# A change to a kernel

A Trainium2 kernel in raw Bass. Each change is traced through the code before it is run; then its result is given, and at the end why.

## The inputs

From the reference program:

~~~python
D_MODEL = 1024
BATCH = 1
SEQ = 512
DEPTH = 4
CTX_LEN = 256
GRID_W = 64
N_MIXERS = 3
EPS = 1e-6
GDN_HEAD_DIM = 128
GDN_QK_HEADS = D_MODEL // GDN_HEAD_DIM
GDN_V_HEADS = 2 * GDN_QK_HEADS
GDN_KEY_DIM = GDN_QK_HEADS * GDN_HEAD_DIM
GDN_VAL_DIM = GDN_V_HEADS * GDN_HEAD_DIM
GDN_CONV_DIM = 2 * GDN_KEY_DIM + GDN_VAL_DIM
GDN_IN_DIM = GDN_CONV_DIM + GDN_VAL_DIM + 4 * GDN_V_HEADS
GDN_CONV_WIDTH = 4
GDN_CHUNK = 64
LRU_WIDTH = D_MODEL
LRU_BLOCKS = 8
LRU_BLOCK = LRU_WIDTH // LRU_BLOCKS
LRU_CONV_WIDTH = 4
LRU_C = 8.0
ATT_HEAD_DIM = 64
ATT_Q_HEADS = D_MODEL // ATT_HEAD_DIM
ATT_KV_HEADS = ATT_Q_HEADS // 4
ATT_GROUP = ATT_Q_HEADS // ATT_KV_HEADS
ATT_Q_DIM = ATT_Q_HEADS * ATT_HEAD_DIM
ATT_KV_DIM = ATT_KV_HEADS * ATT_HEAD_DIM
ATT_IN_DIM = 2 * ATT_Q_DIM + 2 * ATT_KV_DIM
ATT_WINDOW = 128
ATT_BLOCK = 128
ROPE_BASE = 10000.0
N_GDN_LAYERS = (DEPTH + 2) // 3
N_LRU_LAYERS = (DEPTH + 1) // 3
N_ATT_LAYERS = DEPTH // 3
~~~

The reference program's inputs, by name, type and shape:

~~~text
x: float32 [1, 512, 1024]
c: float32 [1, 1024]
ctx: float32 [1, 256, 1024]
c_ctx: float32 [1024]
ada_w: float32 [4, 1024, 3072]
ada_b: float32 [4, 3072]
norm_pre: float32 [4, 1024]
norm_post: float32 [4, 1024]
gdn_w_in: float32 [2, 1024, 6208]
gdn_conv_w: float32 [2, 4, 4096]
gdn_a_log: float32 [2, 2, 16]
gdn_dt_bias: float32 [2, 2, 16]
gdn_g_norm: float32 [2, 128]
gdn_w_out: float32 [2, 2048, 1024]
lru_w_in: float32 [1, 1024, 2048]
lru_conv_w: float32 [1, 4, 1024]
lru_conv_b: float32 [1, 1024]
lru_w_ra: float32 [1, 2, 8, 128, 128]
lru_b_ra: float32 [1, 2, 1024]
lru_w_ri: float32 [1, 2, 8, 128, 128]
lru_b_ri: float32 [1, 2, 1024]
lru_lam: float32 [1, 2, 1024]
lru_w_out: float32 [1, 1024, 1024]
att_w_in: float32 [1, 1024, 2560]
att_sinks: float32 [1, 16]
att_w_out: float32 [1, 1024, 1024]
~~~

## The kernel

This version passes the check below. Parts that the changes do not touch are left out, as marked.

~~~python
from contextlib import ExitStack
import numpy as np
import concourse.bass as bass
from concourse import mybir
F32 = mybir.dt.float32
U32 = mybir.dt.uint32
BF16 = mybir.dt.bfloat16
ACT = mybir.ActivationFunctionType
ALU = mybir.AluOpType
AX = mybir.AxisListType
ds = bass.ds
D = 1024
P = 128
KD = D // P
SEQ, CTX = 512, 256
T = CTX + SEQ
NT = T // P
CT = CTX // P
DEPTH = 4
EPS = 1e-6
PARTS = ((0, CTX), (CTX, T))
GH = 8
# ... lines 23 to 25 left out
AKV, AGRP, AHD, WIN = 4, 4, 64, 128
ROPE_BASE, GRID_W = 10000.0, 64
LNEXP = "natural_log_exp_and_others"
# ... lines 29 to 61 left out
    def __init__(self, env, name, per=1, step=1, loops=1):
# ... lines 63 to 67 left out
        self.sem, self.base = entry
        self.per, self.step, self.n = per, step, 0
        entry[1] += loops * per * step
    def at(self, h, k=None):
        k = self.per if k is None else k
        return h * (self.per * self.step) + (self.base + k * self.step)
# ... lines 74 to 76 left out
def hold(env, eng):
    eng.sem_inc(env.held, 1)
# ... lines 79 to 83 left out
def build(nc, a):
    ctx = ExitStack()
    with ctx:
        env = Env()
        env.raised = []
        env.nc, env.ctx, env.a, env.counted = nc, ctx, a, {}
        env.lead, env.tail_load = {}, {}
        sb = lambda n, s, d=F32: ctx.enter_context(nc.sbuf_tensor(n, s, d))
        env.cst = sb("cst", [P, CST_W])
        env.mask = sb("mask", [P, MASK_W], U32)
        env.vec = sb("vec", [P, 5, P])
        env.mod = sb("mod", [P, DEPTH, 24, 2])
        env.amul = sb("amul", [P, DEPTH, KD, 2])
        env.gmul = sb("gmul", [P, DEPTH, KD, 2])
        env.stat = sb("stat", [P, 8, 16])
        env.epsc = sb("epsc", [P, 4])
        env.identb = sb("identb", [P, P], BF16)
        env.x = sb("x", [P, NT, D])
        env.hT = sb("hT", [P, KD, T])
        env.W = sb("W", [P, 6, KD, P])
        arena_bytes = (nc.sbuf_bytes_remaining() if callable(nc.sbuf_bytes_remaining) else nc.sbuf_bytes_remaining) - 256
        arena_bytes = arena_bytes // 64 * 64
        env.arena_w = arena_bytes // 4
        env.arena = sb("arena", [P, env.arena_w])
        env.ps = ctx.enter_context(nc.psum_tensor("ps", [P, 8, 512], F32))
        env.ident, env.ones, env.upper, env.lower, env.cap_f, env.cap_b, env.perm = (
            env.cst[:, i * P:(i + 1) * P] for i in range(7))
        env.cos, env.sin = (env.cst[:, 7 * P + i * SEQ:7 * P + (i + 1) * SEQ] for i in range(2))
        env.band = env.cst[:, 7 * P + 2 * SEQ:]
        env.m4 = env.mask[:].rearrange("p (two l c) -> p two l c", two=2, l=LEVELS)
        env.held = ctx.enter_context(nc.semaphore("held"))
        env.bar = ctx.enter_context(nc.semaphore("phase_done"))
        phases = [start_phase(env), ada_norm_phase(env)]
        gdn_i = 0
        for l in range(LAYERS_RUN):
# ... lines 119 to 121 left out
            elif l % 3 == 1:
# ... lines 123 to 156 left out
def carve(env, specs):
    o, out = 0, {}
    for name, shape, *count in specs:
        n = int(np.prod(shape))
        views = []
        for _ in range(count[0] if count else 1):
# ... lines 163 to 165 left out
            elif len(shape) == 3:
# ... lines 167 to 172 left out
def flat(ap):
    return ap.rearrange("p a b -> p (a b)")
# ... lines 175 to 179 left out
    env.ada_wsem = [Sig(env, f"ada_w{i}", 1, 16, DEPTH) for i in range(ADA_CHUNKS)]
# ... lines 181 to 237 left out
ADA_ARENA = [("w", (ADA_CHUNKS, KD, 512)), ("cc", (KD, 32)), ("part", (2, 512)), ("sel", (2,)), ("rows", (5, P)), ("junk", (2, D))]
# ... lines 239 to 241 left out
def ada_norm_phase(env):
# ... lines 243 to 259 left out
    def sync(sp):
        with sp.Fori(0, DEPTH - 1) as h:
            for c in range(NCH):
                sp.wait_ge(used.sem, used.at(h, c + 1))
                hold(env, sp)
                ada_load(env, sp, v, wsem, ds(h + 1, 1), c)
        sp.wait_ge(tr.sem, tr.at(0))
    def tensor(pe):
# ... lines 268 to 276 left out
        with pe.Fori(0, DEPTH) as h:
            for c in range(NCH + 1):
# ... lines 279 to 286 left out
                if c >= 1:
# ... lines 288 to 290 left out
                    for m in range(4):
                        mm = pe.matmul(env.ps[:, 2 + i, 2 * m:2 * m + 2], v.part[:, i, m * P:(m + 1) * P], v.sel,
                                       start=True, stop=True)
                    mm.then_inc(summed.sem, 1)
    def scalar(act):
# ... lines 296 to 304 left out
        def layers(lo, hi):
            with act.Fori(lo, hi) as h:
                for c in range(NCH):
                    act.wait_ge(used.sem, used.at(h, c + 1))
                    act.wait_ge(summed.sem, summed.at(h, c + 1 - 2))
                    act.copy(v.part[:, c % 2], env.ps[:, c % 2, :]).then_inc(kept.sem, 1)
# ... lines 311 to 383 left out
class Seq:
    def __init__(self, env, name, keys, step=1, inner=None):
# ... lines 386 to 391 left out
        self.sem, self.base, self.step, self.n = entry[0], entry[1], step, 0
# ... lines 393 to 395 left out
    def at(self, *key):
        if key not in self.place:
            assert key[0] not in self.units, (self.name, key)
            return self.base
        return self.base + self.step * (self.place[key] + 1)
    def up(self, *key):
        assert self.keys[self.n] == key, (self.name, self.keys[self.n], key)
        self.n += 1
# ... lines 404 to 411 stand in the diff
COST = {"0": (1,) * 8, "1": (2,) * 8, "G": (0.52,) * 3, "t": (0.26,) * 3, "k": (0.26,) * 3}
def fill_plan(last):
    plan, done, uses, before, last_in = {}, {}, [], {}, {}
    bank = 6
    for n in range(-2, GU + 1):
        unit, tile = 0 <= n + 1 < GU, n < 2 * GH - 2
        fresh = unit and n >= 0
        short = last and n % 2 == 1
        steps = []
        def add(use, b, lo=0, hi=None):
# ... lines 422 to 429 left out
        wide = ["V0", "V1"] * fresh + ["Z0"] * (fresh and not last)
        order += (["o1"] if last else ["o0", "o1"]) * (0 <= n - 1 < GU)
        order += wide
        if n == -2:
            order = ["X0", "X1", "V0", "V1"] + ["Z0"] * (not last) + ["Z1", "x0", "x1"]
        for use in order:
# ... lines 436 to 438 left out
        at = 0
        for use in normed:
# ... lines 441 to 448 left out
        for i, use in enumerate(small):
# ... lines 450 to 456 left out
        evenly = sum(step[3] for step in steps if step[0][0] != "t") - sum(FILL[:2])
        share = max(evenly / sum(FILL[2:]), 0.5) + 0.001
        spent, goal, at = 0.0, 0.0, 0
        for p in range(POS):
            goal += 99 if p >= POS - 2 else FILL[p] if p < 2 else FILL[p] * share
# ... lines 462 to 473 left out
def gdn_phase(env, l, j):
    a = env.a
    last = l == DEPTH - 1
    LO = CTX if last else 0
    w_in = a["gdn_w_in"][j]
    NEG, KDEC, DCH, COL = range(4)
# ... lines 480 to 491 stand in the diff
    U = range(GU)
    SLOTS = range(-2, GU + 1)
    TILES = range(-2, 2 * GH - 2)
    BOTH = range(2)
    seq = lambda name, keys, step=1: Seq(env, "gdn_" + name, keys, step)
# ... lines 497 to 505 left out
    wx = seq("w_x", [(n,) for n in TILES], 16)
    wv = seq("w_v", [(m,) for m in U], 16)
    wz = seq("w_z", [(m,) for m in U], 16)
    gl = seq("g_row", [(m, d) for m in U for d in BOTH], 16)
    gcap = seq("g_capped", [(m, d) for m in U for d in BOTH])
    garg = seq("g_arg", [(m, d) for m in U for d in BOTH])
    gexp = seq("g_exp", [(m, d) for m in U for d in BOTH])
    eg = seq("eg", [(m, d) for m in U for d in BOTH], 16)
    st = seq("st", [(m,) for m in U], 16)
    ad = Seq(env, "gdn_fill_done", uses, inner=range(GU - 2))
    aev = Seq(env, "gdn_fill_kept", uses, inner=range(GU - 2))
# ... lines 517 to 523 stand in the diff
    inm = seq("inm", [(m, lv, d, k) for m in U for lv in range(LEVELS) for d in BOTH for k in "mt"])
    rf = seq("rf", [(m, k, d) for m in U for k in ("r0", "t1", "t2", "t3") for d in BOTH])
    rev = seq("rev", [(m, i, d) for m in U for i in range(3) for d in BOTH])
    xlo = seq("xlo", [(m, d) for m in U for d in BOTH])
    m1 = seq("m1", [(m, d) for m in U for d in BOTH])
    mtf = seq("mtf", [(m, d) for m in U for d in BOTH])
    qkd = seq("qkd", [(m, d) for m in U for d in BOTH])
    qdd = seq("qdd", [(m, d) for m in U for d in BOTH])
    convx = seq("convx", [(n, i) for n in TILES for i in range(4)])
    convv = seq("convv", [(m, i) for m in U for i in range(4)])
    sx = seq("silu_x", [(n, i) for n in TILES for i in range(1 if last and n % 2 else 0, 2)])
    sv = seq("silu_v", [(m, i) for m in U for i in range(2)])
    sqx = seq("sqx", [(n,) for n in TILES])
    xrs = seq("x_rs", [(n,) for n in TILES])
    nrm = seq("nrm", [(n,) for n in TILES])
    kkn = seq("kkn", [(h,) for h in range(GH)])
# ... lines 540 to 543 left out
    out_at = lambda s: not last or s >= CT
    rve = seq("rve", [(m, s, d, k) for m in U for s in range(NT) for d in BOTH for k in "kv" if (s < NT - 1 if k == "k" else out_at(s))])
    ro = seq("ro", [(m, s, d) for m in U for s in range(NT) for d in BOTH])
# ... lines 547 to 553 left out
    g_tail = [flat(t)[:, i * 256:(i + 1) * 256] for t in v.NAT + v.MF + [v.KK] for i in range(3)]
# ... lines 555 to 565 left out
    def sc_col(kind, c, m, d):
        return v.table[:, (kind * NT + c) * 2 + d, m:m + 1]
# ... lines 568 to 571 left out
    def halves(t):
        return t.rearrange("p (i c) n -> p i (c n)", i=2)
    def cols(c):
        return slice(c * P, (c + 1) * P)
    def padcols(c):
        o = PAD_AT[0] + c * P if c < CT else PAD_AT[1] + (c - CT) * P
# ... lines 578 to 585 stand in the diff
        return -2 if n == -1 else n
    def q_from(n):
        return CTX if last and n % 2 else 0
    first_x = flat(v.OT)[:, 0:D].rearrange("p (k n) -> p k n", k=KD) if l else env.W[:, 0]
    def load_first(sp):
        sp.dma_start(first_x, w_in.rearrange("(k p) n -> p k n", p=P)[:, :, KC_:KC_ + P]).then_inc(*wx.up(-2))
    if l:
        env.lead[l] = (load_first, first_x, wx.sem, wx.at(-2), before[-2, "X1"][0])
# ... lines 594 to 600 left out
    def sync(sp):
        wk = w_in.rearrange("(k p) n -> p k n", p=P)
        def load_x(n):
            h = (n + 2) // 2
            c = (KC_ if n % 2 == 0 else QC) + h * P
            sp.dma_start(env.W[:, 0], wk[:, :, c:c + P]).then_inc(*wx.up(n))
        def load_v(m):
            sp.dma_start(env.W[:, 1], wk[:, :, VC + m * P:VC + (m + 1) * P]).then_inc(*wv.up(m))
        def load_z(m):
# ... lines 610 to 616 stand in the diff
                sp.dma_start(env.W[:, k % 3].rearrange("p a b -> p (a b)"), w_tail[:, k]).then_inc(*tw[k % 3].up(k, "w"))
                sp.dma_start(g_tail[k], a["scratch"][k][:, CTX:CTX + 256]).then_inc(*tw[k % 3].up(k, "g"))
        if l:
            ahead(sp)
        sp.wait_ge(t_set.sem, t_set.at("zero"))
        column = lambda t, d: a[t][j, d:d + 1].rearrange("o n -> n o")
# ... lines 623 to 628 left out
        for d in BOTH:
            sp.dma_start(a["sums"][d], R2[32 * d:32 * d + 16]).then_inc(*t_row.up(d, 0))
            sp.dma_start(a["rows"][d], R5[32 * d:32 * d + 16]).then_inc(*t_row.up(d, 1))
        sp.wait_ge(t_row.sem, t_row.at(1, 1))
        load_g(0)
        for n in SLOTS:
            m = n + 1
            if 0 <= m < GU:
                sp.wait_ge(ro.sem, ro.at(m - 2, NT - 1, 1))
# ... lines 638 to 646 stand in the diff
            if n == GU - 1:
                load_tail(3, 6)
            if n - 1 in U:
                sp.wait_ge(og.sem, og.at(n - 1, 1))
                sp.dma_start(a["scratch"][n - 1][:, LO:T], v.OT[:, (n - 1) % 2, LO:T]).then_inc(*st.up(n - 1))
            if 0 <= m and m + 1 < GU:
# ... lines 653 to 656 left out
            if n == GU - 2:
                sp.wait_ge(st.sem, st.at(n - 1))
                sp.wait_ge(ad.sem, ad.at(n, "Z1"))
                sp.wait_ge(rf.sem, rf.at(m, "t1", 1))
                load_tail(0, 3)
            if n == GU - 1:
                load_tail(6, GU - 2)
                sp.wait_ge(st.sem, st.at(GU - 2))
                load_tail(GU - 2, TAIL_K)
                env.tail_load[l](sp)
        sp.wait_ge(st.sem, st.at(GU - 1))
    def tensor(pe):
        ps = env.ps
        def table(p):
# ... lines 671 to 675 left out
            if p == 5:
                pe.wait_ge(t_dve.sem, t_dve.at("tok1"))
                pe.wait_ge(t_set.sem, t_set.at("hot1"))
                for d in BOTH:
                    mm = pe.matmul(ps[:, 4 + d, 0:NT * 16], hot[:, d], tokT[:, :, 32 * d:32 * d + 16], start=True, stop=True)
# ... lines 681 to 684 left out
        def fill(n, use, i, steps):
            m, part = max(n + 1, 0), int(use[1])
            b, prev = before[n, use]
            t0, t1 = PARTS[part % 2]
            starts = i == 0 or (use == "G0" and q_from(n) and i == CT)
            if starts and prev:
                pe.wait_ge(aev.sem, aev.at(*prev))
            if use[0] in "XVZ":
                slot = "XVZ".index(use[0])
                if i == 0 and (part == 0 or q_from(n) and use[0] == "X" or last and use[0] == "Z"):
# ... lines 695 to 700 left out
            elif use[0] in "ox":
# ... lines 702 to 706 left out
            else:
                c = 3 * part + i
# ... lines 709 to 713 left out
                elif use[0] == "k":
# ... lines 715 to 721 left out
        def forward(lo, hi):
            for k, t, i in tail[lo:hi]:
                if t == 0 and i == 0:
                    pe.wait_ge(tw[k % 3].sem, tw[k % 3].at(k, "g"))
                if k == 0:
                    pe.wait_ge(mtf.sem, mtf.at(GU - 1, t))
# ... lines 728 to 732 left out
        def levels(m, p, sides=BOTH):
# ... lines 734 to 744 left out
            elif p < 15 and p % 2:
                lv = (p - 1) // 2
                s = 1 << lv
                for d in BOTH:
                    pe.wait_ge(inm.sem, inm.at(m, lv - 1, d, "t"))
                    mcol = half_cols(Mb[d], s, d)
# ... lines 751 to 754 left out
            elif p < 15:
# ... lines 756 to 767 left out
            elif p == 15:
                for d in BOTH:
                    pe.wait_ge(inm.sem, inm.at(m, LEVELS - 1, d, "t"))
                    pe.wait_ge(nlo.sem, nlo.at(m, d, "low"))
                    for c in range(NT):
                        for i, part in enumerate((NATb[d][:, c], v.NLOb[d][:, c], NLLb[d][:, c], v.nidb)):
                            pe.matmul(unit(d, c), part, Mb[d][:, c], start=(i == 0), stop=False)
                        mm = pe.matmul(unit(d, c), env.identb[:], env.identb[:], start=False, stop=True)
                    mm.then_inc(*rf.up(m, "r0", d))
            elif p == 16:
                for d in BOTH:
# ... lines 779 to 782 left out
                    mm.then_inc(*rf.up(m, "t1", d))
            elif p == 17:
                for d in BOTH:
                    pe.wait_ge(rev.sem, rev.at(m, 1, d))
                    pe.wait_ge(m1.sem, m1.at(m, d))
                    for c in range(NT):
                        mm = pe.matmul(unit(d, c), Xb[d][:, c], Mb[d][:, c], start=False, stop=True, skip_group_check=True)
                    mm.then_inc(*rf.up(m, "t2", d))
            else:
                for d in sides:
# ... lines 793 to 795 left out
                    mm.then_inc(*rf.up(m, "t3", d))
        def scan(m, p):
            s = p // 3 if p != 1 else 0
            for d in BOTH:
# ... lines 800 to 804 left out
                elif p % 3 == 1:
# ... lines 806 to 811 left out
                    pe.matmul(ps[:, 4 + d, P:2 * P], MT[d][:, c], v.R[:, d] if s else v.vtok[:, c],
                              start=True, stop=True).then_inc(*rv.up(m, s, d))
                else:
# ... lines 815 to 818 left out
                        mm = pe.matmul(ps[:, 4 + d, 2 * P:3 * P], v.ktok[:, c], v.VK[:, d], start=True, stop=True)
                    if not out_at(s):
                        mm.then_inc(*ro.up(m, s, d))
                        continue
                    pe.wait_ge(qkd.sem, qkd.at(m, d))
# ... lines 824 to 830 stand in the diff
                fill(-2, use, i, steps)
        pe.wait_ge(t_pad.sem, t_pad.at("w"))
        project(pe, env, 4, (0, 1)).then_inc(*t_mm.up("rows"))
        for n in SLOTS:
            if n == GU:
                forward(TAIL_LEFT, TAIL_SUM)
            for p in range(POS):
                if n == -2:
                    table(p)
# ... lines 840 to 845 left out
                if n == GU - 1:
# ... lines 847 to 850 left out
    def scalar(act):
        ps = env.ps
        hold(env, act)
        act.preload_act_table_set(LNEXP)
        act.wait_ge(t_ld.sem, t_ld.at("al1"))
        act.activation(alc, alc, ACT.Exp).then_inc(*t_act.up("al"))
        def soft():
            act.wait_ge(t_dve.sem, t_dve.at("abs"))
            act.activation(R1, R1, ACT.Exp, scale=-1.0).then_inc(*t_act.up("e1"))
            act.wait_ge(t_act.sem, t_act.at("e1"))
            act.activation(R1, R1, ACT.Ln, bias=env.epsc[:, 3:4]).then_inc(*t_act.up("l1"))
        def table(p):
            if p == 2:
                act.wait_ge(t_dve.sem, t_dve.at("gcb"))
                act.activation(R5[0:64], R2[0:64], ACT.Exp).then_inc(*t_act.up("eg"))
            if p == 4:
                act.wait_ge(t_dve.sem, t_dve.at("tok1"))
                for d in BOTH:
                    act.activation(tab[:, NEG, :, d], tokT[:, :, 32 * d:32 * d + 16], ACT.Exp).then_inc(*t_act.up(f"neg{d}"))
            if p == 6:
                act.wait_ge(t_dve.sem, t_dve.at("kt1"))
                act.activation(tab[:, KDEC], tab[:, KDEC], ACT.Exp).then_inc(*t_act.up("kdec"))
                for d in BOTH:
                    act.activation(tab[:, DCH, :, d], ps[:, 4 + d, 0:NT * 16].rearrange("p (c n) -> p c n", n=16),
                                   ACT.Exp).then_inc(*t_act.up(f"dch{d}"))
                act.wait_ge(t_act.sem, t_act.at("dch1"))
        def keep(n, use):
            m, part = max(n + 1, 0), int(use[1])
            b = before[n, use][0]
            t0, t1 = PARTS[part % 2]
# ... lines 881 to 887 stand in the diff
            if use[0] == "X":
                act.wait_ge(convx.sem, convx.at(n - 1, 3))
                act.copy(v.pad[:, 0, padded], src).then_inc(*aev.up(n, use))
            elif use[0] == "V":
                act.wait_ge(convv.sem, convv.at(m - 1, 3))
                act.wait_ge(ad.sem, ad.at(n - 1, "t1"))
                act.copy(v.pad[:, 1, padded], src).then_inc(*aev.up(n, use))
# ... lines 895 to 900 stand in the diff
                else:
                    act.wait_ge(qkd.sem, qkd.at(n, 1))
                c = CT if part == 0 and q_from(n) else 0
                act.copy((v.KK if n % 2 == 0 else v.QK)[:, 3 * part + c:3 * part + 3], three[:, c:3]).then_inc(*aev.up(n, use))
            elif use[0] == "k":
                act.wait_ge(ro.sem, ro.at(n, NT - 2, 1))
                act.copy(v.ktok[:, 3 * part:3 * part + 3], three).then_inc(*aev.up(n, use))
            elif use[0] == "t":
                act.wait_ge(rr.sem, rr.at(n, NT - 1, 1))
                act.copy(v.vtok[:, 3 * part:3 * part + 3], three).then_inc(*aev.up(n, use))
            else:
                sc, e = (1.0 / P, 0) if use[0] == "o" else (1.0, 0) if n % 2 == 0 else (float(P), 1)
                act.activation(v.sq[:, t0:t1], src, ACT.Ln, scale=sc, bias=env.epsc[:, e:e + 1]).then_inc(*aev.up(n, use))
                if part == 1:
                    act.wait_ge(aev.sem, aev.at(n, use))
                    done_sig = ors.up(n - 1) if use[0] == "o" else xrs.up(n)
                    lo = LO if use[0] == "o" else q_from(n)
                    act.activation(v.sq[:, lo:T], v.sq[:, lo:T], ACT.Exp, scale=-0.5).then_inc(*done_sig)
        def levels(m, p):
            for d in BOTH:
                if p == 2:
                    act.wait_ge(natd.sem, natd.at(m, d))
                    act.copy(NATb[d], NAT[d]).then_inc(*natb.up(m, d))
                elif p < 15 and p % 2:
# ... lines 925 to 929 left out
                elif p == 15:
                    act.wait_ge(rf.sem, rf.at(m, "r0", d))
                    act.copy(halves(Xb[d]), both_banks(d)).then_inc(*rev.up(m, 0, d))
                elif p == 16:
                    act.wait_ge(rf.sem, rf.at(m, "t1", d))
                    act.copy(halves(Mb[d]), both_banks(d)).then_inc(*rev.up(m, 1, d))
                elif p == 17:
                    act.wait_ge(rf.sem, rf.at(m, "t2", d))
                    act.copy(halves(MTb[d]), both_banks(d)).then_inc(*rev.up(m, 2, d))
# ... lines 939 to 946 stand in the diff
                act.wait_ge(rv.sem, rv.at(m, s, d))
                if s < NT - 1:
                    act.activation(v.VK[:, d], ps[:, 4 + d, P:2 * P], ACT.Copy,
                                   scale=sc_col(KDEC, c, m, d)).then_inc(*rve.up(m, s, d, "k"))
                if out_at(s):
                    act.copy(v.V[:, d], ps[:, 4 + d, P:2 * P]).then_inc(*rve.up(m, s, d, "v"))
        def silu_x(n):
# ... lines 954 to 958 left out
                act.wait_ge(ksd.sem, ksd.at(h - 1))
            else:
                act.wait_ge(qdd.sem, qdd.at(n, 1))
            for i, (t0, t1) in enumerate(PARTS):
                if t0 < q_from(n):
# ... lines 964 to 969 stand in the diff
                act.activation(v.pad[:, 1, PAD_AT[i]:PAD_AT[i] + t1 - t0], v.acc[:, 1, t0 + 2 * i:t1 + 2 * i],
                               ACT.Silu).then_inc(*sv.up(m, i))
        act.wait_ge(t_set.sem, t_set.at("pad"))
        for p in range(2):
            for use in done[-2, p]:
                keep(-2, use)
        soft()
        for n in SLOTS:
            m = n + 1
# ... lines 979 to 991 stand in the diff
                    silu_x(n)
                if p == 14 and m in U:
                    silu_v(m)
                for use in done[n, p] if n > -2 or p >= 2 else []:
                    keep(n, use)
                if p == POS - 1 and m in U:
                    hold(env, act)
                    act.preload_act_table_set(LNEXP)
    def vector(dve):
        ps = env.ps
# ... lines 1002 to 1019 left out
        dve.tensor_copy(hot[:, 0], env.ident[:, P - 1:P].broadcast_to([P, P])).then_inc(*t_set.up("hot0"))
        dve.tensor_copy(hot[:, 1], env.ident[:, 0:1].broadcast_to([P, P])).then_inc(*t_set.up("hot1"))
# ... lines 1022 to 1031 left out
        dve.tensor_tensor(R0, R0, R1, ALU.add).then_inc(*t_dve.up("sp"))
        dve.wait_ge(t_dve.sem, t_dve.at("sp"))
# ... lines 1034 to 1042 left out
        dve.tensor_copy(tokT[:, 0:4], ps[:, 2, :].rearrange("p (c n) -> p c n", n=P)).then_inc(*t_dve.up("tok0"))
        dve.tensor_copy(tokT[:, 4:6], ps[:, 3, 0:2 * P].rearrange("p (c n) -> p c n", n=P)).then_inc(*t_dve.up("tok1"))
        dve.wait_ge(t_dve.sem, t_dve.at("tok1"))
        for d in BOTH:
            dve.tensor_tensor(tab[:, COL, :, d], tokT[:, :, 64 + 32 * d:80 + 32 * d], tokT[:, :, 32 * d:32 * d + 16],
# ... lines 1048 to 1057 left out
        def conv(i, tile, sig, key, lo):
            col = lambda w: convt[:, w, tile:tile + 1]
            acc, pad = v.acc[:, i], v.pad[:, i]
            lo = lo + 2 if lo else 0
            dve.tensor_scalar(acc[:, lo:CONVW], pad[:, lo:CONVW], col(0), None, ALU.mult).then_inc(*sig.up(key, 0))
            for w in range(1, 4):
                dve.wait_ge(sig.sem, sig.at(key, w - 1))
# ... lines 1065 to 1077 stand in the diff
                    wide = lambda t: t.rearrange("p (b s) -> p b s", s=s).unsqueeze(1).broadcast_to([P, NT, 64 // s, s])
                    bank = lambda b: ps[:, b, 0:384].rearrange("p (c b s) -> p c b s", c=NT, s=s)
                    if lv == 0:
                        dve.wait_ge(minit.sem, minit.at(m, d, "t"))
                        dve.wait_ge(inx.sem, inx.at(m, 0, d))
                        src_m, src_t = bank(2 * d), bank(2 * d + 1)
# ... lines 1084 to 1086 left out
                    hold(env, dve)
                    dve.copy_predicated(half_cols(Mb[d], s, d), wide(env.m4[:, d, lv]), src_m).then_inc(*inm.up(m, lv, d, "m"))
                    hold(env, dve)
                    dve.copy_predicated(half_cols(MTb[d], s, 1 - d), wide(env.m4[:, 1 - d, lv]), src_t).then_inc(*inm.up(m, lv, d, "t"))
            elif p == 16:
# ... lines 1092 to 1094 left out
            elif p == 17:
                for d in BOTH:
                    dve.wait_ge(rev.sem, rev.at(m, 1, d))
                    dve.wait_ge(rv.sem, rv.at(m - 1, NT - 1, d))
                    dve.tensor_tensor(halves(MT[d]), halves(MTb[d]), both_banks(d), ALU.add).then_inc(*m1.up(m, d))
            else:
                for d in BOTH:
                    dve.wait_ge(rf.sem, rf.at(m, "t3", d))
                    dve.tensor_tensor(halves(MT[d]), halves(MT[d]), both_banks(d), ALU.add).then_inc(*mtf.up(m, d))
# ... lines 1104 to 1116 stand in the diff
                c = chunk(d, s)
                if p % 3 == 0:
                    dve.wait_ge(rks.sem, rks.at(m, s, d))
                    dve.scalar_tensor_tensor(v.R[:, d], ps[:, 4 + d, 0:P], sc_col(NEG, c, m, d), v.vtok[:, c],
                                             ALU.mult, ALU.add).then_inc(*rr.up(m, s, d))
                else:
                    dve.wait_ge(ro.sem, ro.at(m, s, d))
                    if s == 0:
                        dve.tensor_copy(v.S[:, d], ps[:, 4 + d, 2 * P:3 * P]).then_inc(*rue.up(m, s, d, "s"))
                    elif s < NT - 1:
# ... lines 1127 to 1131 left out
                    if s == LO // P and d == 0:
# ... lines 1133 to 1136 left out
                        dve.tensor_tensor(ot, ot, ps[:, 4 + d, 3 * P:4 * P], ALU.add).then_inc(*rue.up(m, s, d, "o"))
        def finish(m):
            ot = v.OT[:, m % 2, LO:T]
            dve.wait_ge(ors.sem, ors.at(m))
            dve.scalar_tensor_tensor(ot, ot, env.vec[:, 1, GN_ROW + j:GN_ROW + j + 1], v.sq[:, LO:T],
                                     ALU.mult, ALU.mult).then_inc(*og.up(m, 0))
# ... lines 1143 to 1158 stand in the diff
                    dve.wait_ge(aev.sem, aev.at(n, "G1"))
                    dve.tensor_tensor(v.KK, v.KK, v.offneg.unsqueeze(1).broadcast_to([P, NT, P]), ALU.mult).then_inc(*kkn.up(n // 2 + 1))
                if p == 7 and n in TILES:
                    h = (n + 2) // 2
                    dve.wait_ge(aev.sem, aev.at(n, "X1"))
                    dve.wait_ge(sx.sem, sx.at(n - 1, 1))
                    conv(0, h + (8 if n % 2 == 0 else 0), convx, n, q_from(n))
                if p == 9 and n - 1 in U:
                    finish(n - 1)
                if p == 13 and m in U:
                    dve.wait_ge(aev.sem, aev.at(vz(n), "V1"))
                    dve.wait_ge(sv.sem, sv.at(m - 1, 1))
                    conv(1, 16 + m, convv, m, 0)
                if p == 14 and n in TILES:
                    t = v.k if n % 2 == 0 else v.q
# ... lines 1174 to 1179 stand in the diff
        idb = env.ident.unsqueeze(1).broadcast_to([P, NT, P])
# ... lines 1181 to 1196 stand in the diff
                    pool.tensor_tensor(NAT[d], NAT[d], NATb[d], ALU.subtract).then_inc(*nlo.up(m, d, "rest"))
                    pool.wait_ge(nlo.sem, nlo.at(m, d, "rest"))
# ... lines 1199 to 1206 stand in the diff
                pool.wait_ge(og.sem, og.at(n - 1, 0))
                lo = q_from(n)
                pool.tensor_tensor(v.sq[:, lo:T], t[:, lo:T], t[:, lo:T], ALU.mult).then_inc(*sqx.up(n))
            if m in U:
                pool.wait_ge(nrm.sem, nrm.at(n if n % 2 else n - 1))
                pool.wait_ge(eg.sem, eg.at(m, 1))
                for d in BOTH:
                    qd = flat(QD[m % 2][d])[:, LO:T]
                    pool.tensor_tensor(qd, qd, v.q[:, LO:T], ALU.mult).then_inc(*qdd.up(m, d))
# ... lines 1216 to 1219 left out
            if n in U:
# ... lines 1221 to 1223 left out
                ot = v.OT[:, n % 2, LO:T]
                pool.tensor_tensor(v.sq[:, LO:T], ot, ot, ALU.mult).then_inc(*osq.up(n))
    return dict(ahead=ahead, sync=sync, tensor=tensor, scalar=scalar, vector=vector, gpsimd=gpsimd)
def lru_phase(env, l):
# ... lines 1228 to 1234 left out
    env.out_ready = out_ready = [(sig, sig.at("g")) for sig in out_ld]
    w_out = a["lru_w_out"][j].rearrange("(k p) n -> p k n", p=P)
    N = range(LRU_N)
    seq = lambda name, keys, step=1: Seq(env, "lru_" + name, keys, step)
# ... lines 1239 to 1253 left out
    ex = seq("decay", per(*two))
# ... lines 1255 to 1267 left out
    env.lead[l] = (load_first, first_u, wu.sem, wu.at(0), 7)
# ... lines 1269 to 1273 left out
    def sync(sp):
# ... lines 1275 to 1280 left out
        def load_g(n):
            for g in range(4):
                sp.dma_start(v.gw[n % 2][:, g], gw[g % 2][g // 2, n]).then_inc(*wg.up(n, g))
# ... lines 1284 to 1288 left out
        load_g(0)
        for n in N:
            if n + 1 < LRU_N:
# ... lines 1292 to 1296 left out
                load_g(n + 1)
# ... lines 1298 to 1315 left out
        ps = env.ps
# ... lines 1317 to 1349 left out
    def scalar(act):
        ps = env.ps
        act.wait_ge(lamd.sem, lamd.at(0, 4))
        hold(env, act)
        act.preload_act_table_set(LNEXP)
        act.activation(v.lam[:, 1], v.lam[:, 1], ACT.Exp, scale=-1.0).then_inc(lama.sem, 1)
# ... lines 1356 to 1363 left out
        for n in N:
# ... lines 1365 to 1380 left out
            for d in range(2):
                act.activation(v.a[n % 2][:, d], v.r[n % 2][:, d], ACT.Exp, scale=v.lam[:, 6, 8 * d + n:8 * d + n + 1]).then_inc(*ex.up(n, d))
# ... lines 1383 to 1474 left out
def att_plan():
    plan, done, order = {}, {}, []
    for w in range(AKV + 1):
# ... lines 1478 to 1481 left out
        last = {use: max(i for _, u, i, c in steps if u == use) for g, use in uses}
        slots = range(ATT_STEP * (w - 1), ATT_STEP * w) if w < AKV else range(ATT_STEP * (w - 1), ATT_Z_LAST + 1)
        each = sum(step[3] for step in steps) / len(slots)
        spent, goal, at = 0.0, 0.0, 0
        for p in slots:
            for third in range(3):
                goal += each * ATT_THIRDS[third] / sum(ATT_THIRDS)
                here = []
                while at < len(steps) and (spent < goal - 1e-6 or (p == slots[-1] and third == 2)):
                    g, use, i, c = steps[at]
                    here.append((g, use, i, i == last[use]))
# ... lines 1493 to 1498 left out
def att_phase(env, l):
# ... lines 1500 to 1503 left out
    v = carve(env, [(name + "1", shape) for name, shape in both] + [
                    ("rot", (SEQ,)), ("sk", (16,)), ("mx", (2, 4)), ("nm", (2, 4)), ("se", (2, 4)), ("es", (2, 4)),
                    ("sums", (2, 4)), ("rec", (2, 4)), ("s", (4, 640), 2), ("pt", (5, 512), 2), ("bandb", (2, P)),
# ... lines 1507 to 1510 left out
    env.out_ready = out_ready = [(sig, sig.at("g")) for sig in out_ld]
    env.out_ld = out_ld
    w_out = a["att_w_out"][j].rearrange("(k p) n -> p k n", p=P)
    plan, done, order = att_plan()
    seq = lambda name, keys, step=1: Seq(env, "att_" + name, keys, step)
    G = range(AKV)
    TILES = range(AKV * NT)
# ... lines 1518 to 1520 left out
    before = {key: order[i - 2] if i >= 2 else (-1, order[i][1]) for i, key in enumerate(order)}
# ... lines 1522 to 1528 left out
    blocks_of = [(n, i) for n in TILES for i in range(len(blocks(n % NT)))]
# ... lines 1530 to 1545 left out
    sed = seq("sink_arg", [(n,) for n in TILES])
    esd = seq("sink_exp", [(n,) for n in TILES])
    den = seq("den", [(n, k) for n in TILES for k in ("sum", "rec")])
    nrm = seq("prob", [(n, r) for n in TILES for r in range(AGRP)])
    tp = seq("turn", blocks_of)
    te = seq("turned", blocks_of)
    pv = seq("values", [(n,) for n in TILES])
    og = seq("gated", [(n,) for n in TILES])
# ... lines 1554 to 1559 left out
    def turns_at(p, part):
# ... lines 1561 to 1563 left out
        i = part if p % 2 == 0 else 2 + part
        if p % 2 == 0 and part == 2:
# ... lines 1566 to 1572 left out
    first_kv = flat(v.s[0])[:, 0:D].rearrange("p (k n) -> p k n", k=KD)
# ... lines 1574 to 1577 left out
    env.lead[l] = (load_first, first_kv, wkv.sem, wkv.at(0, 1), fill_bank("KV1"))
    def sync(sp):
# ... lines 1580 to 1603 left out
        sp.dma_start(v.sk, flat_dram(a["att_sinks"][j]).partition_broadcast(P)).then_inc(*skl.up("all"))
# ... lines 1605 to 1631 left out
    def tensor(pe):
        ps = env.ps
        pe.wait_ge(cst.sem, cst.at("pdup1"))
        def fill(g, use, i, end):
# ... lines 1636 to 1653 left out
            elif use == "vt":
                mm = pe.transpose(ps[:, b, i * AHD:(i + 1) * AHD], v.kv[AHD:P, i * P:(i + 1) * P], env.ident[AHD:P, AHD:P])
            elif use[0] == "k":
                pe.wait_ge(aev.sem, aev.at(g, "KV1"))
                src = v.kv[0:AHD, lanes(use)]
                mm = pe.matmul(ps[:, b, 0:CTX if use == "kd0" else SEQ], flat(v.pdup if use == "kp" else v.dup)[0:AHD], src,
# ... lines 1660 to 1735 left out
    def scalar(act):
        ps = env.ps
        def keep(g, use):
# ... lines 1739 to 1743 left out
            elif use[0] == "Q":
                act.wait_ge(sc.sem, sc.at(ATT_STEP * (g - 1) - 1, 1))
                act.activation(v.q[g % 2][:, int(use[1]), lanes(use)], src, ACT.Copy, scale=SC).then_inc(*aev.up(g, use))
            elif use == "kd0":
                act.wait_ge(sc.sem, sc.at(ATT_STEP * (g - 1) - 1, 1))
                act.copy(v.k[g % 2][:, 0:CTX], src).then_inc(*aev.up(g, use))
            elif use == "vt":
# ... lines 1751 to 1755 left out
        def exps(p):
# ... lines 1757 to 1759 left out
            for i in range(2):
# ... lines 1761 to 1765 left out
                act.activation(v.s[n % 2][:, r, 0:w], pair_cols(w, i), ACT.Exp, bias=v.nm[:, n % 2, r:r + 1],
                               accum_out=v.sums[:, n % 2, r:r + 1]).then_inc(*ex.up(p, i))
            if pair == 1:
                act.wait_ge(sed.sem, sed.at(n))
                act.activation(v.es[:, n % 2], v.se[:, n % 2], ACT.Exp).then_inc(*esd.up(n))
# ... lines 1771 to 1785 left out
    def vector(dve):
        ps = env.ps
# ... lines 1788 to 1819 left out
        def normalise(n):
            w = len(blocks(n % NT)) * P
            dve.wait_ge(esd.sem, esd.at(n))
            dve.tensor_tensor(v.rec[:, n % 2], v.sums[:, n % 2], v.es[:, n % 2], ALU.add).then_inc(*den.up(n, "sum"))
# ... lines 1824 to 1884 left out
    at = lambda k: env.arena_w // 8 * 8 - (k + 1) * (D + T)
    return (lambda k: env.arena[:, at(k):at(k) + D]), (lambda k: env.arena[:, at(k) + D:at(k) + D + T])
def out_phase(env, l):
# ... lines 1888 to 1891 left out
    last = l == DEPTH - 1
    tiles = list(range(CT, NT)) + ([] if last else list(range(CT)))
# ... lines 1894 to 1898 left out
    order = [(s[0], int(s[1])) for s in (TAIL_ORDER if joint else OUT_ORDER) if int(s[1]) < len(tiles) and not (last and s[0] != "Y")]
    turn = {} if last else TAIL_TURN if joint else OUT_TURN
# ... lines 1901 to 1910 left out
    seq = lambda name, keys, step=1: Seq(env, "out_" + name, keys, step)
# ... lines 1912 to 1917 left out
    env.tail_load[l] = tail_load
# ... lines 1919 to 1928 left out
    xsq = seq("x_square", per(0 if last else 1))
    xvar = seq("x_var", per(0 if last else 1))
    xstd = seq("x_std", per(0 if last else 1))
    xrs = seq("x_rstd", per(0 if last else 1))
    xnd = seq("x_norm", per(0 if last else 1))
    trd = seq("turned", per(0 if last else 1))
    hta = seq("h_act", per(0 if last else 4))
    htd = seq("h_dve", per(0 if last else 4))
    stored = seq("stored", per(1) if last else [], 16)
    def sync(sp):
        g0 = CTX if last else 0
# ... lines 1940 to 1948 left out
        if not last:
            env.lead[l + 1][0](sp)
        if last:
# ... lines 1952 to 1961 left out
    def tensor(pe):
        ps = env.ps
# ... lines 1964 to 1994 left out
        if joint:
            for at, k in enumerate(ks[:KC - 4]):
# ... lines 1997 to 2002 left out
                if at in TAIL_TURN_AT and not last:
# ... lines 2004 to 2024 left out
        if not last:
# ... lines 2026 to 2032 left out
    def scalar(act):
        ps = env.ps
# ... lines 2035 to 2038 left out
        for stage, n in order:
# ... lines 2040 to 2050 left out
            elif stage == "X":
# ... lines 2052 to 2064 left out
    def vector(dve):
        ps = env.ps
# ... lines 2067 to 2073 left out
        for stage, n in order:
# ... lines 2075 to 2092 left out
            elif stage == "X":
# ... lines 2094 to 2109 left out
def kernel(**inputs):
# ... lines 2111 to 2115 left out
    for name in _INS:
        arrays[f"in_{name}"] = np.ascontiguousarray(inputs[name])
        aps[name] = nc.dram_tensor(f"in_{name}", arrays[f"in_{name}"].shape, F32, kind="ExternalInput").ap()
    for name, arr, dt in (("cst", cst, F32), ("mask", mask, U32)):
        arrays[f"in_{name}"] = arr
        aps[name] = nc.dram_tensor(f"in_{name}", arr.shape, dt, kind="ExternalInput").ap()
    aps["rows"] = nc.dram_tensor("decay_rows", (2, 16, T), F32).ap()
    aps["sums"] = nc.dram_tensor("decay_sums", (2, 16, T), F32).ap()
    aps["scratch"] = nc.dram_tensor("gated", (16, P, T), F32).ap()
    aps["out"] = nc.dram_tensor("out_0", (1, SEQ, D), F32, kind="ExternalOutput").ap()
    build(nc, aps)
    return _run(nc, [arrays], core_ids=[0]).results[0]["out_0"]
~~~

## The check

Each version is built for the chip and then run in the instruction-level simulator with its race detector on. The run must end, and the outputs must be finite and agree with the reference within bounds. A version can fail by a data race, a semaphore race, a deadlock, NaN or inf, wrong values, a read of memory that it has not written, or a refusal by the build. The simulator fills memory that was never written with NaN and refuses most reads of bytes that still belong to an earlier tile. The race detector takes semaphore waits and drains, with what follows from them, as order. Queue order serves between TensorE's matmuls and transposes, except in the row-tile case below; on another engine it does not order a compute instruction's write after an earlier compute instruction's read, whatever the distance. It also counts as data races, when nothing orders them, two engines on one PSUM bank and 32-partition quadrant, reads included; two matmuls from different row tiles of one tiling mode into one bank and quadrant; and two Pool instructions in which different Q7 cores both read or both write the same 16 partitions, the cores being counted from each operand's start partition. A wait on an engine's compute instruction covers its earlier compute instructions. Most reads of SBUF or PSUM bytes last written under another tensor's name are refused, padding included.

## Change 1, to the kernel above

~~~diff
--- before.py
+++ after.py
@@ -404,8 +404,9 @@
         return self.sem, self.step
 GU = 2 * GH
 POS = 19
-G_AT = 8
-FILL = (6, 5, 4, 5, 5, 4, 5, 5, 3, 5, 5, 4, 5, 5, 5, 4, 7, 0)
+G_AT = 11
+EXP_AT = 13
+FILL = (5, 5, 4, 5, 5, 4, 5, 5, 3, 5, 5, 4, 5, 5, 5, 4, 7, 0)
 AFTER = {"x": 12, "G": 15, "k": 15, "t": POS - 2}
 FIRST = {"X0": 0, "X1": 1, "V0": 2, "V1": 4, "Z0": 6, "Z1": 8, "x0": 12, "x1": 12, "G0": 16, "G1": 16}
 SPLIT = {2: (8,), 4: (5, 6, 8), 6: (4, 5, 6, 7, 8)}
@@ -480,12 +481,12 @@
     v = carve(env, [("pad", (2, PADW)), ("acc", (2, CONVW)), ("q", (T,)), ("k", (T,)), ("kS", (T,)), ("sq", (T,)),
                     ("vtok", (NT, P)), ("ktok", (NT, P)), ("sz", (2, T)), ("KK", (NT, P)), ("QK", (NT, P)),
                     ("OT", (2, T)), ("S", (2, P)), ("R", (2, P)), ("V", (2, P)), ("VK", (2, P)), ("offneg", (P,)),
-                    ("NAT", (NT, P), 2), ("MF", (NT, P), 2), ("MT", (NT, P), 2), ("QKD", (NT, P), 4),
+                    ("NAT", (NT, P), 2), ("MF", (NT, P), 2), ("MT", (NT, P), 2), ("QKD", (NT, P), 2),
                     ("Xb", (NT, P), 2), ("NATb", (NT, P), 2), ("Mb", (NT, P), 2), ("MTb", (NT, P), 2), ("NLOb", (NT, P), 2), ("nidb", (P,)),
-                    ("gexp", (2, T)), ("table", (4 * NT * 2, 16))])
+                    ("gexp", (2, T), 2), ("table", (4 * NT * 2, 16))])
     XLb, NLLb = ([flat(t).bitcast(BF16)[:, i * T:(i + 1) * T].rearrange("p (c n) -> p c n", c=NT) for t in v.MF] for i in range(2))
     NAT, MF, MT, Xb, NATb, Mb, MTb = v.NAT, v.MF, v.MT, v.Xb, v.NATb, v.Mb, v.MTb
-    QKD = [[v.QKD[2 * u + d] for d in range(2)] for u in range(2)]
+    QKD = v.QKD
     qdw = env.W[:, 3:6].rearrange("p a b c -> p (a b c)").rearrange("p (i c n) -> p i c n", i=4, c=NT)
     QD = [[qdw[:, 2 * u + d] for d in range(2)] for u in range(2)]
     plan, done, uses, before = fill_plan(last)
@@ -517,7 +518,7 @@
     natd = seq("nat", [(m, d) for m in U for d in BOTH])
     natb = seq("natb", [(m, d) for m in U for d in BOTH])
     nlo = seq("nlo", [(m, d, k) for m in U for d in BOTH for k in ("rest", "mid", "low")])
-    minit = seq("minit", [(m, d, k) for m in U for d in BOTH for k in "mt"])
+    minit = seq("minit", [(m, d, k) for m in U for k in "mt" for d in BOTH])
     inx = seq("inx", [(m, lv, d) for m in U for lv in range(LEVELS) for d in BOTH])
     inxe = seq("inxe", [(m, lv, d) for m in U for lv in range(1, LEVELS) for d in BOTH])
     iny = seq("iny", [(m, lv, d) for m in U for lv in range(1, LEVELS) for d in BOTH])
@@ -578,8 +579,8 @@
         return slice(o, o + P)
     tab = v.table.rearrange("p (k c d) n -> p k c d n", k=4, c=NT)
     R0, R1, R2, R3, R5 = (flat(t) for t in (MF[0], MF[1], MT[0], MT[1], NAT[1]))
-    tokT = QKD[0][0]
-    hot = QKD[0][1]
+    tokT = QKD[0]
+    hot = QKD[1]
     sgn, dtc, alc = (env.stat[:, 6, i:i + 1] for i in range(3))
     wraw, wpad = env.W[:, 3, :, 0:64], env.W[:, 4]
     def vz(n):
@@ -610,7 +611,7 @@
             sp.dma_start(env.W[:, 2], wk[:, :, ZC + m * P:ZC + (m + 1) * P]).then_inc(*wz.up(m))
         def load_g(m):
             for d in BOTH:
-                sp.dma_start(v.gexp[:, d], a["sums"][d, m].partition_broadcast(P)).then_inc(*gl.up(m, d))
+                sp.dma_start(v.gexp[m % 2][:, d], a["sums"][d, m].partition_broadcast(P)).then_inc(*gl.up(m, d))
         def load_tail(k0, k1):
             for k in range(k0, k1):
                 sp.wait_ge(td.sem, td.at(k - 3))
@@ -638,9 +639,10 @@
                 sp.wait_ge(qdd.sem, qdd.at(m - 1, 1))
                 for d in BOTH:
                     sp.dma_start(flat(QD[m % 2][d]), a["rows"][d, m].partition_broadcast(P)).then_inc(*eg.up(m, d))
-            if 0 <= m and m + 1 < GU:
-                sp.wait_ge(gexp.sem, gexp.at(m, 1))
-                load_g(m + 1)
+            if n > -2 and n + 2 in U:
+                sp.wait_ge(gcap.sem, gcap.at(n + 1, 1))
+                sp.wait_ge(qkd.sem, qkd.at(n, 1))
+                load_g(n + 2)
             if n + 1 in TILES:
                 sp.wait_ge(ad.sem, ad.at(n, "X1"))
                 load_x(n + 1)
@@ -824,7 +826,7 @@
                     if s > 0:
                         pe.wait_ge(qdd.sem, qdd.at(m, d))
                         pe.matmul(ps[:, 4 + d, 3 * P:4 * P], v.S[:, d], QD[m % 2][d][:, c], start=True, stop=False)
-                    pe.matmul(ps[:, 4 + d, 3 * P:4 * P], v.V[:, d], QKD[m % 2][d][:, c], start=(s == 0),
+                    pe.matmul(ps[:, 4 + d, 3 * P:4 * P], v.V[:, d], QKD[d][:, c], start=(s == 0),
                               stop=True).then_inc(*ro.up(m, s, d))
         for p in range(2):
             for use, i, steps in plan[-2, p]:
@@ -881,7 +883,7 @@
             src = ps[:, b, 0:t1 - t0]
             three = ps[:, b, 0:384].rearrange("p (c n) -> p c n", n=P)
             padded = slice(PAD_AT[part % 2], PAD_AT[part % 2] + t1 - t0)
-            if use[0] == "x" and (part == 0 or q_from(n)):
+            if use[0] == "x" and (part == 0 or q_from(n)) and n == -2:
                 hold(env, act)
                 act.preload_act_table_set(LNEXP)
             act.wait_ge(ad.sem, ad.at(n, use))
@@ -895,6 +897,9 @@
             elif use[0] == "Z":
                 act.wait_ge(og.sem, og.at(m - 2, 1))
                 act.activation(v.sz[:, m % 2, t0:t1], src, ACT.Silu).then_inc(*aev.up(n, use))
+                if part == 0 and n in TILES and n > -2:
+                    hold(env, act)
+                    act.preload_act_table_set(LNEXP)
             elif use[0] == "G":
                 if n % 2 == 0:
                     act.wait_ge(natd.sem, natd.at(n + 1, 1))
@@ -939,8 +944,7 @@
         def decay(m):
             for d in BOTH:
                 act.wait_ge(garg.sem, garg.at(m, d))
-                act.wait_ge(ro.sem, ro.at(m - 2, NT - 1, d))
-                act.activation(flat(QKD[m % 2][d]), v.gexp[:, d], ACT.Exp).then_inc(*gexp.up(m, d))
+                act.activation(v.gexp[m % 2][:, d], v.gexp[m % 2][:, d], ACT.Exp).then_inc(*gexp.up(m, d))
         def values(m, s):
             for d in BOTH:
                 c = chunk(d, s)
@@ -964,6 +968,9 @@
                     continue
                 act.activation((v.k if n % 2 == 0 else v.q)[:, t0:t1], v.acc[:, 0, t0 + 2 * i:t1 + 2 * i],
                                ACT.Silu).then_inc(*sx.up(n, i))
+            if n == -1 or last and n > -2:
+                hold(env, act)
+                act.preload_act_table_set(LNEXP)
         def silu_v(m):
             act.wait_ge(convv.sem, convv.at(m, 3))
             for i, (t0, t1) in enumerate(PARTS):
@@ -979,13 +986,12 @@
             for p in range(POS):
                 if n == -2:
                     table(p)
-                if p == 0 and m in U:
-                    decay(m)
-                bare = n not in TILES or q_from(n)
-                if m in U and p == 1 and bare:
+                if m in U and p == 0:
                     levels(m, 2)
-                elif m in U and p >= 2 and not (p == 2 and bare):
+                elif m in U and p > 2:
                     levels(m, p)
+                if p == EXP_AT and n + 2 in U:
+                    decay(n + 2)
                 if n in U and p % 3 == 1 and p <= 16:
                     values(n, p // 3)
                 if p == 9 and n in TILES:
@@ -1065,13 +1071,7 @@
                 dve.scalar_tensor_tensor(acc[:, lo:CONVW], pad[:, lo + w:w + CONVW], col(w), acc[:, lo:CONVW],
                                          ALU.mult, ALU.add).then_inc(*sig.up(key, w))
         def levels(m, p):
-            if p == 1:
-                for d in BOTH:
-                    dve.wait_ge(kkn.sem, kkn.at(m // 2))
-                    dve.wait_ge(gexp.sem, gexp.at(m, d))
-                    dve.wait_ge(nlo.sem, nlo.at(m - 1, d, "low"))
-                    dve.tensor_tensor(NAT[d], v.KK, QKD[m % 2][d], ALU.mult).then_inc(*natd.up(m, d))
-            elif p < 15:
+            if p < 15:
                 lv = (p - 2) // 2
                 s = 1 << lv
                 for d in BOTH:
@@ -1104,13 +1104,19 @@
         def exponents(m):
             for d in BOTH:
                 dve.wait_ge(gcap.sem, gcap.at(m, d))
-                g = v.gexp[:, d].rearrange("p (c n) -> p c n", c=NT)
+                g = v.gexp[m % 2][:, d].rearrange("p (c n) -> p c n", c=NT)
                 dve.tensor_tensor(g, g, tab[:, COL, :, d, m:m + 1].broadcast_to([P, NT, P]), ALU.add).then_inc(*garg.up(m, d))
+        def matrix(m):
+            for d in BOTH:
+                dve.wait_ge(kkn.sem, kkn.at(m // 2))
+                dve.wait_ge(gexp.sem, gexp.at(m, d))
+                dve.wait_ge(nlo.sem, nlo.at(m - 1, d, "low"))
+                dve.tensor_tensor(flat(NAT[d]), flat(v.KK), v.gexp[m % 2][:, d], ALU.mult).then_inc(*natd.up(m, d))
         def score(m):
             for d in BOTH:
                 dve.wait_ge(aev.sem, aev.at(m - 1 if m % 2 == 0 else m - 2, "G1"))
-                c = LO // P
-                dve.tensor_tensor(QKD[m % 2][d][:, c:NT], QKD[m % 2][d][:, c:NT], v.QK[:, c:NT], ALU.mult).then_inc(*qkd.up(m, d))
+                dve.wait_ge(ro.sem, ro.at(m - 1, NT - 1, d))
+                dve.tensor_tensor(flat(QKD[d])[:, LO:T], v.gexp[m % 2][:, d, LO:T], flat(v.QK)[:, LO:T], ALU.mult).then_inc(*qkd.up(m, d))
         def scan(m, p):
             s = p // 3
             for d in BOTH:
@@ -1143,16 +1149,15 @@
             dve.wait_ge(og.sem, og.at(m, 0))
             dve.wait_ge(aev.sem, aev.at(vz(m - 1), "Z1"))
             dve.tensor_tensor(ot, ot, v.sz[:, m % 2, LO:T], ALU.mult).then_inc(*og.up(m, 1))
-        exponents(0)
         for n in SLOTS:
             m = n + 1
             for p in range(POS):
-                if p == G_AT and m in U and m + 1 in U:
-                    exponents(m + 1)
-                if m in U and (p in (1, 17) or (p >= 2 and p % 2 == 0)):
+                if p == 0 and n in U:
+                    score(n)
+                if p == G_AT and n + 2 in U:
+                    exponents(n + 2)
+                if m in U and (p == 17 or (p >= 2 and p % 2 == 0)):
                     levels(m, p)
-                if p == 1 and n in U:
-                    score(n)
                 if n in U and 2 <= p <= 17 and p % 3 != 1:
                     scan(n, p)
                 if p == 17 and n % 2 == 0 and n + 2 in U:
@@ -1174,6 +1179,8 @@
                     dve.wait_ge(xrs.sem, xrs.at(n))
                     lo = q_from(n)
                     dve.tensor_tensor(t[:, lo:T], t[:, lo:T], v.sq[:, lo:T], ALU.mult).then_inc(*nrm.up(n))
+            if n + 2 in U:
+                matrix(n + 2)
     def gpsimd(pool):
         pool.wait_ge(t_set.sem, t_set.at("hot1"))
         pool.wait_ge(t_dve.sem, t_dve.at("neg"))
@@ -1181,16 +1188,17 @@
         def capped(m):
             for d in BOTH:
                 pool.wait_ge(gl.sem, gl.at(m, 1))
-                g = v.gexp[:, d].rearrange("p (c n) -> p c n", c=NT)
+                g = v.gexp[m % 2][:, d].rearrange("p (c n) -> p c n", c=NT)
                 cap = (env.cap_f, env.cap_b)[d].unsqueeze(1).broadcast_to([P, NT, P])
                 pool.tensor_tensor(g, g, cap, ALU.add).then_inc(*gcap.up(m, d))
-        capped(0)
         for n in SLOTS:
             m = n + 1
             if m in U:
                 for d in BOTH:
+                    pool.wait_ge(rf.sem, rf.at(m - 1, "t2", d))
+                    pool.tensor_copy(Mb[d], idb).then_inc(*minit.up(m, d, "m"))
+                for d in BOTH:
                     pool.wait_ge(rf.sem, rf.at(m - 1, "t3", d))
-                    pool.tensor_copy(Mb[d], idb).then_inc(*minit.up(m, d, "m"))
                     pool.tensor_copy(MTb[d], idb).then_inc(*minit.up(m, d, "t"))
                 for d in BOTH:
                     pool.wait_ge(natb.sem, natb.at(m, d))
@@ -1199,8 +1207,8 @@
                     pool.tensor_copy(v.NLOb[d], NAT[d]).then_inc(*nlo.up(m, d, "mid"))
                     pool.wait_ge(nlo.sem, nlo.at(m, d, "mid"))
                     pool.tensor_tensor(NLLb[d], NAT[d], v.NLOb[d], ALU.subtract).then_inc(*nlo.up(m, d, "low"))
-            if m in U and m + 1 in U:
-                capped(m + 1)
+            if n + 2 in U:
+                capped(n + 2)
             if n in TILES:
                 t = v.k if n % 2 == 0 else v.q
                 pool.wait_ge(sx.sem, sx.at(n, 1))
~~~

### Trace

**Step 1, hunks in order.**
- `G_AT` 8→11, new `EXP_AT = 13`, `FILL[0]` 6→5: DVE/ACT positions and the PE fill plan.
- `carve`: `QKD` 4→2 views, `gexp` 1→2 views of (2, T); `QKD = v.QKD`.
- `minit`: same keys, counted m,m,t,t.
- `tokT`, `hot` become `QKD[0]`, `QKD[1]`.
- `load_g` targets `v.gexp[m % 2]`; sync loads unit n+2 in slot n after gcap(n+1,1) and qkd(n,1).
- PE scan reads `QKD[d]`.
- ACT: table preloads moved; `decay` in place in gexp, at p 13 for n+2, its `ro` wait gone; `levels(m, 2)` at p 0.
- DVE: NAT product moves from p 1 to `matrix(n + 2)` at slot end; `score(n)` at p 0 writes QKD; `exponents(n + 2)` at p 11.
- Pool: Mb reset waits t2, not t3; `capped(n + 2)`.

**Step 2, space.** QKD loses 2·768 words and gexp gains 2·768 words. The total and the offset of `table` are unchanged. Xb through nidb move down 1536 words. `env.tail_load[l](sp)` writes near the arena top in slot 15. Its exact range is left out. gexp, the view that grew under `table`, is last used by score(15), whose DVE instructions are at p 0 of slot 15. Is that ordered? Sync at n = 15 first waits `og.at(14, 1)`, a DVE instruction at p 9 of slot 15, so score(15) is covered.

**Step 3, tokT and hot.** The old decay(0) overwrote these; the new first writer is score(0) in slot 0. It waits `aev.at(-1, "G1")`, an ACT event of slot -1. PE read hot at p 5 of slot -2 and ACT read tokT at p 4, both earlier on queues that this wait covers (ACT waits `ad` from PE). The DVE's own tokT reads precede matrix(0), whose natd(0) ACT waits for in slot -1 at p 0 before that G1 keep. The overwrite is ordered.

**Step 4, gexp life, first trips.** Unit 0: sync waits `t_row.at(1, 1)`, then load_g(0). Pool slot -2 capped(0) waits gl(0,1). DVE slot -2 p 11 waits gcap(0), ACT p 13 waits garg(0), and matrix(0) waits gexp(0). Unit 1: sync slot -1 waits gcap(0,1), and qkd(-1) is the base. It writes gexp[1], which is fresh.
Unit 2 returns to gexp[0]: sync slot 0 waits gcap(1,1) and qkd(0,1). score(0) is the last reader, and matrix(0) is earlier on DVE. ACT's read and write of the buffer lie behind gexp(0), which DVE waited for. Middle trip n = 7: load_g(9) waits gcap(8) and qkd(7). Last n = 13: load_g(15) waits gcap(14) and qkd(13). No buffer is reloaded early. Can two loads share a gl count? Each pair is issued only after gcap of the previous unit, which followed its full gl count, so no increments mix.

**Step 5, NAT and its aliases.** R5 is NAT[1], sent to `rows` by DMA. matrix(0) now writes it in slot -2. Its chain gexp(0) ← garg ← gcap ← gl(0) starts after sync waited t_row(1,1), the completion of those DMAs. For unit m, matrix waits `nlo.at(m - 1, d, "low")`, Pool's last read of NAT, and natb(m-1) is behind Pool's own wait. `kkn`: in even slot n, DVE raises kkn(n/2+1) at p 17, before matrix(n+2). In odd n, (n+2)//2 was raised a slot earlier.

**Step 6, KK and QK overwrites.** ACT's G keep in even slot n waits natd(n+1,1), now matrix(n+1) at the end of slot n-1: unit n+1 is the last reader of the old KK. Odd slots wait qkd(n,1), which is p 0 of the same slot. Both resolve before p 16.

**Step 7, NATb written at p 0.** ACT waits only natd(m). Does that cover PE's p 15 reads of NATb for unit m-1? In slot n-1 DVE runs levels(m-1, 18), which waits rf "t3", before matrix(m). PE order puts r0 before t3, so the wait covers them. Pool's read of NATb is covered by nlo "low". ACT `p > 2` skips only p 1 and p 2; nothing but the natb copy was ever done there.

**Step 8, Mb reset after t2.** The t3 operands are in lines left out. The printed ones are suggestive: Mb holds the t1 copy, t2 reads `Xb`, `Mb`, and rev(m,2) then puts the new sum into MTb for t3. Printed accesses show no Mb use after t2. ACT's rev 1 write precedes t2. MTb is still reset after t3. DVE level 0 waits minit(d,"t"), which in the new counting is behind both "m" increments.

**Step 9, QKD.** score(m) waits `ro.at(m - 1, NT - 1, d)`, the last PE read of QKD[d]. PE waits qkd(m,d) before reading. In the last layer only LO:T is written and only output chunks are read, the same range the old multiply covered. score's gexp read was ordered by matrix(n)'s wait on gexp(n).

**Step 10, cycles.** Slot n: DVE p 0 needs ro(n-1) and G1 from slot n-1 (n even) or n-2 (n odd). Sync then loads g(n+2), having passed ro(n-1) and qdd(n), both slot n-1 events. Pool needs rf(n), natb(n+1) from ACT p 0, then gl(n+2). DVE p 11 needs gcap(n+2), and ACT p 13 needs garg. Pool's sqx follows capped, needs ACT p 9, and feeds x fills at p ≥ 12. matrix(n+2) at slot end needs ACT p 13. Nothing points to a later place. Slot -2 has no m, so Pool goes straight to capped(0). n = 14 and 15 skip all n+2 calls on every engine.

**Step 11, fill plan.** One cost unit less at p 0, with the share rising about 1/71. Could a keep slip behind a DVE wait? X is 24 units, against p 7. The cumulative shortfall is about one unit at p 1 and half a unit by p 9, with X ready near p 4. The o1 keep against `finish` at p 9 is no tighter: its order line puts it right after X. ACT and PE could proceed through p 10 without later DVE work, which leaves some margin. Bank reuse stays behind `aev.at(*prev)`.

**Step 12, activation tables.** Z0 then preloads LNEXP, and a later Silu needs another set. The Trainium skill's page "ScalarE: Activation LUTs" says a compiler pass puts a load before every activation that needs one, so placement costs time only. `held` is not waited on in the printed lines.

**Step 13, legality.** The new flat operands are fp32 SBUF, start at partition 0 and have equal shapes [P, 768] or [P, T-LO]. Pool touches no PSUM.

**Step 14, weighing.** No printed line gives a fault. The riskiest new access is the Mb reset after t2, closed as far as printed by `pool.wait_ge(rf.sem, rf.at(m - 1, "t2", d))` behind PE's last visible Mb read. Next is the gexp reload, closed by `sp.wait_ge(qkd.sem, qkd.at(n, 1))`. The remaining doubt is the unseen t3 operands (a race) and the shifted plan (a hang). The forecast is a pass.

Verdict before the run: it passes the check (chance of passing: 83 in 100).

### Result

The version passed the check. It also gave the right result on a Trainium2 chip.

## Why change 1 passed

A near version failed with a semaphore race:

~~~text
SemaphoreRace: Pool (I-36477) waits for semaphore $135 gdn_g_row >= 48, which can be met by SP (I-162) (incremented it to 32), SP (I-163) (incremented it to 48) and also by SP (I-171) (incremented it to 64), SP (I-172) (incremented it to 80): on hardware the wait may pass after either.
~~~

From that version to this one:

~~~diff
--- before.py
+++ after.py
@@ -641,4 +641,5 @@
                     sp.dma_start(flat(QD[m % 2][d]), a["rows"][d, m].partition_broadcast(P)).then_inc(*eg.up(m, d))
             if n > -2 and n + 2 in U:
+                sp.wait_ge(gcap.sem, gcap.at(n + 1, 1))
                 sp.wait_ge(qkd.sem, qkd.at(n, 1))
                 load_g(n + 2)
~~~

The place most easily broken is the first load after `load_g(0)`, `load_g(1)` in slot -1. There `qkd.at(-1, 1)` is only the base, so `sp.wait_ge(qkd.sem, qkd.at(n, 1))` holds nothing back. The line that orders it is `sp.wait_ge(gcap.sem, gcap.at(n + 1, 1))`: `capped(0)` raises gcap only after `pool.wait_ge(gl.sem, gl.at(m, 1))` has seen both unit-0 loads.

The near version lacks only that line. Its Pool wait for `gdn_g_row >= 48` could be met by I-162 and I-163 (to 32 and 48) or by I-171 and I-172 (to 64 and 80). These are likely the pairs of `load_g(0)` and `load_g(1)`, and the wait that of `capped(0)`; the lines that set the base are left out. In later slots, qkd(n) already implies gcap(n+1), because `matrix(n + 1)` waits gexp(n+1) on DVE before `score(n)`. Separate gexp buffers protect the bytes but not the count.

The rule is in the message, and the Trainium skill's page "DMA: Bandwidth & Descriptors" gives the chip side: DMAs in flight on one semaphore can fill each other's count. The chip run gave the right result for the passing version; the near version on a chip is not run.

The trace in hindsight. The forecast was right. Step 4 decided it: it saw that qkd(-1) is the base, then asked whether two loads can share a gl count and closed that with gcap following the full count. It did not say that slot -1 is the only slot where that wait alone does the work. Step 8 rested on the left-out t3 operands and step 11 on left-out plan lines and an assumed share near 1; the pass shows no race or hang from either in the simulator, and the chip run gave the right result. Step 2's tail range stays unprinted, though the pass raised no fault there.

To carry over. When a double-buffered DMA load is issued a unit earlier on one counting semaphore, check at the first trip, where "previous unit" waits fall to the base, that the consumer's full-count wait has passed, or the increments it counts have all arrived, before the next load starts.
